# A change to a kernel

A Trainium2 kernel in raw Bass. Each change is traced through the code before it is run; then its result is given, and at the end why.

## The inputs

From the reference program:

~~~python
D_MODEL = 1024
BATCH = 1
SEQ = 256
DEPTH = 2
N_MIXERS = 2
N_A_LAYERS = (DEPTH + 1) // 2
N_B_LAYERS = DEPTH // 2
NORM_EPS = 1e-6
A_WIDTH = 2 * D_MODEL
A_GROUPS = 8
A_CHUNK = 128
A_GROUP_DIM = A_WIDTH // A_GROUPS
B_HEADS = 4
B_KEY_DIM = D_MODEL // 2
B_VAL_DIM = D_MODEL
B_HEAD_K = B_KEY_DIM // B_HEADS
B_HEAD_V = B_VAL_DIM // B_HEADS
B_GATE_RANK = 16
B_GATE_NORM = 16.0
B_CHUNK = 64
B_PROJ = 2 * B_KEY_DIM + 2 * B_VAL_DIM + B_GATE_RANK
P_HEADS = 8
P_NKEYS = 128
P_EXPERTS = P_NKEYS * P_NKEYS
P_QDIM = 256
P_HALF = P_QDIM // 2
P_TOPK = 16
P_BLOCK = 128
kernel_name = "hybrid_gmlp_gla_peer_trunk"
_drawn_inputs = setup_inputs
def setup_inputs(seed: int = 0) -> dict:
    key = jax.random.key(seed)
    ks = jax.random.split(key, 24)
    f32 = jnp.float32
    def nrm(k, shape, scale):
        return jax.random.normal(k, shape, f32) * scale
    return {
        "x": nrm(ks[0], (BATCH, SEQ, D_MODEL), 1.0),
        "norm_mix": 1.0 + nrm(ks[1], (DEPTH, D_MODEL), 0.02),
        "norm_ffn": 1.0 + nrm(ks[2], (DEPTH, D_MODEL), 0.02),
        "final_norm": 1.0 + nrm(ks[3], (D_MODEL,), 0.02),
        "a_w_in": nrm(ks[4], (N_A_LAYERS, D_MODEL, 2 * A_WIDTH), D_MODEL ** -0.5),
        "a_b_in": nrm(ks[5], (N_A_LAYERS, 2 * A_WIDTH), 0.02),
        "a_ln_g": 1.0 + nrm(ks[6], (N_A_LAYERS, A_WIDTH), 0.02),
        "a_ln_b": nrm(ks[7], (N_A_LAYERS, A_WIDTH), 0.02),
        "a_w_s": nrm(ks[8], (N_A_LAYERS, A_GROUPS, A_CHUNK, A_CHUNK), A_CHUNK ** -0.5),
        "a_b_s": 1.0 + nrm(ks[9], (N_A_LAYERS, A_GROUPS, A_CHUNK), 0.02),
        "a_w_out": nrm(ks[10], (N_A_LAYERS, A_WIDTH, D_MODEL), A_WIDTH ** -0.5),
        "b_w_in": nrm(ks[11], (N_B_LAYERS, D_MODEL, B_PROJ), D_MODEL ** -0.5),
        "b_w_g2": nrm(ks[12], (N_B_LAYERS, B_GATE_RANK, B_KEY_DIM), B_GATE_RANK ** -0.5),
        "b_b_g": nrm(ks[13], (N_B_LAYERS, B_KEY_DIM), 0.02),
        "b_norm": 1.0 + nrm(ks[14], (N_B_LAYERS, B_HEAD_V), 0.02),
        "b_w_out": nrm(ks[15], (N_B_LAYERS, B_VAL_DIM, D_MODEL), B_VAL_DIM ** -0.5),
        "p_w_q": nrm(ks[16], (DEPTH, D_MODEL, P_HEADS * P_QDIM), D_MODEL ** -0.5),
        "p_k1": nrm(ks[17], (DEPTH, P_NKEYS, P_HALF), P_HALF ** -0.5),
        "p_k2": nrm(ks[18], (DEPTH, P_NKEYS, P_HALF), P_HALF ** -0.5),
        "p_u": nrm(ks[19], (DEPTH, P_EXPERTS, D_MODEL), D_MODEL ** -0.5),
        "p_v": nrm(ks[20], (DEPTH, P_EXPERTS, D_MODEL), P_HEADS ** -0.5),
    }
def setup_inputs(seed=0):
    import zlib
    import numpy as np
    out = dict(_drawn_inputs(seed))
    spreads = {}
    factors = {'final_norm': 2.986, 'b_b_g': 6.669, 'b_norm': 3.887}
    for name, (base, spread) in spreads.items():
        noise = np.random.default_rng([zlib.crc32(name.encode()), seed]).standard_normal(out[name].shape)
        drawn = base * np.exp(spread * noise) if base else spread * noise
        out[name] = __import__('jax').numpy.asarray(drawn.astype(out[name].dtype))
    for name, factor in factors.items():
        out[name] = (out[name] * factor).astype(out[name].dtype)
    return out
~~~

## The kernel

This version passes the check below. Parts that the changes do not touch are left out, as marked.

~~~python
from contextlib import ExitStack
import numpy as np
import concourse.bass as bass
from concourse import mybir
F32 = mybir.dt.float32
F32R = mybir.dt.float32r
BF16 = mybir.dt.bfloat16
U32 = mybir.dt.uint32
ALU = mybir.AluOpType
ACT = mybir.ActivationFunctionType
AX = mybir.AxisListType
P = 128
D = 1024
KB = D // P
T = 256
TT = T // P
TILE = 1024
BANK = 512
EPS = 1e-6
A_WIDTH = 2048
A_GROUPS = 8
A_GDIM = A_WIDTH // A_GROUPS
A_BLOCKS = 2 * A_WIDTH // TILE
YB = A_WIDTH // P
B_HEADS = 4
B_HK = 128
B_HV = 256
B_KEY = B_HEADS * B_HK
B_RANK = 16
B_LEVELS = 7
P_HEADS = 8
P_ROWS = 2 * P_HEADS
NK = 128
TOPK = 16
PICKS = P_HEADS * TOPK
N_SMALL = 6
GROUP = 4
GROUPS = T // GROUP
TURN_AT = 88
N_LATE = 2 * GROUPS // 4
RAW_SLOTS = 4
SPLIT_SLOTS = 2
LOWEST = -3.0e38
N_AIN = A_BLOCKS * KB
N_AOUT = YB
N_WQ = P_ROWS
N_EXP = NK
N_BQK = 2 * B_KEY // P
N_BRV = 2 * KB
N_BOUT = KB
AIN = 0
AOUT = AIN + N_AIN
WQ = [AOUT + N_AOUT, 0]
UT = [WQ[0] + N_WQ, 0]
VT = [UT[0] + N_EXP, 0]
BQK = VT[0] + N_EXP
BRV = BQK + N_BQK
BOUT = BRV + N_BRV
# ... lines 59 to 61 left out
TILES = VT[1] + N_EXP
def lo_count(n):
    return n + 1 - N_LATE * sum(n >= VT[l] for l in range(2))
def trunk(nc, t, out):
    with ExitStack() as ctx:
        def sb(name, shape, dt=F32):
            return ctx.enter_context(nc.sbuf_tensor(name, shape, dt))
        def sem(name):
            return ctx.enter_context(nc.semaphore(name))
# ... lines 71 to 73 left out
        hT_hi = sb("hT_hi", [P, KB, T], F32R)
        hT_lo = sb("hT_lo", [P, KB, T], F32R)
# ... lines 76 to 85 left out
        rstd = sb("rstd", [P, TT])
        v_sum = sb("v_sum", [P, TT, 2])
        v_mean = sb("v_mean", [P, TT])
        head_sum = sb("head_sum", [P, TT, P_HEADS])
        head_inv = sb("head_inv", [P, TT, P_HEADS])
        def overlay(parts):
            with ExitStack() as own:
                return [own.enter_context(nc.sbuf_tensor(*p)) for p in parts]
# ... lines 94 to 121 left out
        (b_in, ln_g, ln_b, zv, zu, wsT, yT_hi, yT_lo) = overlay([
            ("b_in", [P, 2 * A_WIDTH], F32),
            ("ln_g", [P, A_WIDTH], F32),
            ("ln_b", [P, A_WIDTH], F32),
            ("zv", [P, TT, A_WIDTH], F32),
            ("zu", [P, TT, A_WIDTH], F32),
# ... lines 128 to 162 left out
        psum = ctx.enter_context(nc.psum_tensor("psum", [P, 8, BANK], F32))
        raw_loaded = [sem(f"raw_loaded{s}") for s in range(RAW_SLOTS)]
        hi_ready, lo_ready, tile_used = sem("hi_ready"), sem("lo_ready"), sem("tile_used")
        numbers_ready = sem("numbers_ready")
        consts_loaded = sem("consts_loaded")
        x_loaded = [sem(f"x_loaded{h}") for h in range(TT)]
        gain_loaded = [sem(f"gain_loaded{i}") for i in range(5)]
        small_loaded, w_g_loaded, gla_loaded = sem("small_loaded"), sem("w_g_loaded"), sem("gla_loaded")
        w_g_hi_ready, w_g_lo_ready = sem("w_g_hi_ready"), sem("w_g_lo_ready")
        half_done = [sem(f"half_done{i}") for i in range(5)]
        ws_masked = sem("ws_masked")
        dve_chain, act_chain = sem("dve_chain"), sem("act_chain")
        x_ready = [sem(f"x_ready{i}") for i in range(5)]
        squares = [sem(f"squares{i}") for i in range(5)]
        ms_ready = [sem(f"ms_ready{i}") for i in range(5)]
        rms_ready = [sem(f"rms_ready{i}") for i in range(5)]
        hn_ready = [sem(f"hn_ready{i}") for i in range(5)]
# ... lines 180 to 182 left out
        ain_biased, ain_gelu = sem("ain_biased"), sem("ain_gelu")
        v_centred, v_squares, v_ms, v_std, v_normed = sem("v_centred"), sem("v_squares"), sem("v_ms"), sem("v_std"), sem("v_normed")
# ... lines 185 to 206 left out
        gcum_done, gcum_copied, qk_copied = sem("gcum_done"), sem("gcum_copied"), sem("qk_copied")
        score_zeroed, diff_ready, decay_ready, qk_decayed, level_done, level_kept = (
            sem("score_zeroed"), sem("diff_ready"), sem("decay_ready"), sem("qk_decayed"), sem("level_done"), sem("level_kept"))
        br_copied, br_normed = sem("br_copied"), sem("br_normed")
        bv_copied, sig_done, silu_done, o_done, o_squares, o_ms, o_rms, o_ready, o_turned, oT_hi_ready, oT_lo_ready = (
            sem("bv_copied"), sem("sig_done"), sem("silu_done"), sem("o_done"), sem("o_squares"), sem("o_ms"), sem("o_rms"),
            sem("o_ready"), sem("o_turned"), sem("oT_hi_ready"), sem("oT_lo_ready"))
        stored = sem("stored")
        def bank_pair(b, n=2):
            return psum[:, b:b + n, :].rearrange("p b c -> p (b c)")
        block = ctx.enter_context(nc.Block())
        @block.sync
        def _(sp):
# ... lines 220 to 222 left out
            def load(src, slot):
                sp.dma_start(raw[slot][:, :], src).then_inc(raw_loaded[slot], 16)
            def stage(name, first, start, end, made=lo_ready, offset=None):
                if offset is None:
                    offset = lo_count(first + start - RAW_SLOTS) - (start - RAW_SLOTS)
                with sp.Fori(start // RAW_SLOTS, end // RAW_SLOTS) as i:
                    for s in range(RAW_SLOTS):
                        sp.wait_ge(made, i * RAW_SLOTS + (offset + s - RAW_SLOTS))
                        load(t[name][i * RAW_SLOTS + s], s)
# ... lines 232 to 248 left out
            for h in range(TT):
                sp.wait_ge(hn_ready[4], h + 1)
                sp.dma_start(out[h], hn[:, h, :]).then_inc(stored, 16)
            sp.wait_ge(stored, 16 * TT)
        @block.gpsimd
        def _(pool):
            def load_gain(i, free, count):
                if free is not None:
                    pool.wait_ge(free, count)
                pool.dma_start(gain_row[:, :], t["gains"][i].partition_broadcast(P)).then_inc(gain_loaded[i], 16)
            load_gain(0, None, 0)
            small = [(wsT[:, :, :], t["w_sT"]), (b_sT[:, :], t["b_sT"]),
                     (b_in[:, :], t["b_in"].partition_broadcast(P)),
                     (ln_g[:, :], t["ln_g"].partition_broadcast(P)), (ln_b[:, :], t["ln_b"].partition_broadcast(P)),
                     (keysT[:, :, :, :], t["keysT"])]
            for dst, src in small:
                pool.dma_start(dst, src).then_inc(small_loaded, 16)
            pool.wait_ge(small_loaded, 16 * N_SMALL)
            pool.affine_select(out=wsT[:, :, :], in_=wsT[:, :, :], compare_op=ALU.is_ge, fill=0.0, base=0,
                               pattern=[[0, A_GROUPS], [1, P]], channel_multiplier=-1).then_inc(ws_masked, 1)
            def late_experts(l):
                pool.wait_ge(shifted[l], TT)
                pool.memset(acts[:, N_EXP - N_LATE:N_EXP, :], 1.0).then_inc(ones_ready[l], 1)
                first = UT[l] + N_EXP - N_LATE
                with pool.Fori(0, N_LATE // RAW_SLOTS) as i:
                    for c in range(RAW_SLOTS):
                        pool.wait_ge(hi_ready, i * RAW_SLOTS + (first + c + 1))
                        pool.tensor_tensor(tile_lo[c % SPLIT_SLOTS][:, :], raw[c][:, :], tile_hi[c % SPLIT_SLOTS][:, :].bitcast(F32),
                                           ALU.subtract).then_inc(late_lo_ready[l], 1)
            load_gain(1, hn_ready[0], TT)
            late_experts(0)
            load_gain(2, gmat_done[0], GROUPS)
            pool.wait_ge(x_ready[2], 4)
            pool.dma_start(w_g[:, :, :], t["w_g"]).then_inc(w_g_loaded, 16)
            gla = [(masks[:, :, :], t["masks"]), (w_g2[:, :], t["w_g2"]),
                   (bg_row[:, :], t["b_g"].partition_broadcast(P)), (bnorm_row[:, :], t["b_norm"].partition_broadcast(P))]
            for dst, src in gla:
                pool.dma_start(dst, src).then_inc(gla_loaded, 16)
            pool.memset(score_in[:, :, :], 0.0).then_inc(score_zeroed, 1)
            def diff(L):
                if L >= 3:
                    pool.wait_ge(qk_decayed, L - 2)
                e = ed[L % 2]
                if L == 1:
                    last = gcum[:, :, P - 1:P].broadcast_to([P, B_HEADS, P])
                    pool.tensor_tensor(e[:, :, 0:P], last, gcum[:, :, 0:P], ALU.subtract)
                    pool.tensor_copy(e[:, :, P:T], gcum[:, :, P:T]).then_inc(diff_ready, 1)
                    return
                m = 1 << (L - 2)
                g4 = gcum[:, :, :].rearrange("p h (b w m) -> p (h b) w m", w=2, m=m)
                e4 = e[:, :, :].rearrange("p h (b w m) -> p (h b) w m", w=2, m=m)
                ref = g4[:, :, 0, m - 1:m].broadcast_to([P, B_HEADS * T // (2 * m), m])
                pool.tensor_tensor(e4[:, :, 0, :], ref, g4[:, :, 0, :], ALU.subtract)
                pool.tensor_tensor(e4[:, :, 1, :], g4[:, :, 1, :], ref, ALU.subtract).then_inc(diff_ready, 1)
            pool.wait_ge(gcum_copied, 1)
            for L in range(1, B_LEVELS + 2):
                diff(L)
            pool.wait_ge(sig_done, 1)
            for h in range(TT):
                g3 = br[:, h, :].rearrange("p (g v) -> p g v", g=B_HEADS)
                pool.tensor_tensor(g3, g3, bnorm_row[:, :].unsqueeze(1).broadcast_to([P, B_HEADS, B_HV]), ALU.mult).then_inc(br_normed, 1)
            load_gain(3, hn_ready[2], TT)
            late_experts(1)
            load_gain(4, gmat_done[1], GROUPS)
        @block.scalar
        def _(act):
            def hi(slot, raw_count, used):
                act.wait_ge(raw_loaded[slot], raw_count)
                if used is not None:
                    act.wait_ge(tile_used, used)
                act.activation(tile_hi[slot % SPLIT_SLOTS][:, :], raw[slot][:, :], ACT.Copy).then_inc(hi_ready, 1)
            def hi_at(n):
                hi(n % RAW_SLOTS, 16 * (n // RAW_SLOTS + 1), n - 1 if n >= SPLIT_SLOTS else None)
            def hi_in(i, c, first):
                n = first + c
                hi(n % RAW_SLOTS, i * 16 + 16 * (n // RAW_SLOTS + 1), i * RAW_SLOTS + (n - 1))
            chained = [0]
            def norm(i):
                act.preload_act_table(ACT.Sqrt)
                for h in range(TT):
                    if i == 0:
                        act.wait_ge(x_loaded[h], 16)
                    else:
                        act.wait_ge(x_ready[i], 2 * h + 2)
                    act.activation(hn[:, h, :], x[:, h, :], ACT.Square, accum_out=sumsq[:, h:h + 1]).then_inc(squares[i], 1)
                    act.wait_ge(ms_ready[i], h + 1)
                    act.activation(rms[:, h:h + 1], meansq[:, h:h + 1], ACT.Sqrt).then_inc(rms_ready[i], 1)
                if i == 4:
                    return
                if i == 0:
                    hi_at(0)
                    hi_at(1)
                for b in range(2 * TT):
                    h, half = b // 2, b % 2
                    act.wait_ge(hn_turned[i], b + 1)
                    act.activation(hT_hi[:, 4 * half:4 * half + 4, h * P:(h + 1) * P],
                                   psum[:, 4 + b, :].rearrange("p (a b) -> p a b", a=4), ACT.Copy).then_inc(hT_hi_ready[i], 1)
            norm(0)
            def a_gelu(j):
                for h in range(TT):
                    act.wait_ge(ain_biased, 2 * TT * j + 2 * h + 2)
                    if j < 2:
                        z = zv[:, h, j * TILE:(j + 1) * TILE]
                        act.activation(z, z, ACT.Gelu, accum_out=v_sum[:, h, j:j + 1]).then_inc(ain_gelu, 1)
                    else:
                        z = zu[:, h, (j - 2) * TILE:(j - 1) * TILE]
                        act.activation(z, z, ACT.Gelu).then_inc(ain_gelu, 1)
            for n in range(2, AOUT + 2):
                hi_at(n)
                j = (n - 2) // KB - 1
                if (n - 2) % KB == 0 and 0 <= j < 3:
                    a_gelu(j)
                if n in (2 * KB + 4, 2 * KB + 5):
                    h = n - 2 * KB - 4
                    act.wait_ge(v_centred, h + 1)
                    act.activation(yT_hi[:, 8 * h:8 * h + 8, :].rearrange("p a b -> p (a b)"), zv[:, h, :],
                                   ACT.Square, accum_out=sumsq[:, h:h + 1]).then_inc(v_squares, 1)
                if n == 2 * KB + 7:
                    act.wait_ge(v_ms, 1)
                    act.activation(rms[:, :], meansq[:, :], ACT.Sqrt).then_inc(v_std, 1)
            a_gelu(3)
            for h in range(TT):
                act.wait_ge(y_turned, h + 1)
                for c in range(4):
                    act.activation(yT_hi[:, 4 * c:4 * c + 4, h * P:(h + 1) * P],
                                   psum[:, 4 * h + c, :].rearrange("p (a b) -> p a b", a=4), ACT.Copy).then_inc(yT_hi_ready, 1)
            for n in range(AOUT + 2, WQ[0] + 2):
                hi_at(n)
# ... lines 377 to 388 left out
                def expert_acts(first, last):
                    with act.Fori(first // RAW_SLOTS, last // RAW_SLOTS) as i:
                        for c in range(RAW_SLOTS):
                            hi_in(i, c, UT[l] + 2)
                            act.wait_ge(tile_used, i * RAW_SLOTS + (UT[l] + c + 1))
                            act.activation(acts[:, i * RAW_SLOTS + c, :], psum[:, c, 0:T], ACT.Gelu).then_inc(gelu_done[l], 1)
# ... lines 395 to 405 left out
                def gated_onehots(token0, slot, ready, used):
                    act.wait_ge(equal2_ready[l], ready)
                    if used is not None:
                        act.wait_ge(gmat_done[l], used)
                    for c in range(GROUP):
                        ins = act.activation(onehot2[:, slot, c, :], equal2[:, slot, :, c], ACT.Copy,
                                             scale=picksT[:, 2, bass.ds(token0 + c, 1)])
                    ins.then_inc(onehot2_ready[l], 1)
                def late_tile(i, c, more):
                    k = N_EXP - N_LATE + c
                    act.wait_ge(tile_used, i * RAW_SLOTS + (UT[l] + k + 1))
                    if c >= SPLIT_SLOTS or not (isinstance(i, int) and i == 0):
                        act.wait_ge(late_gated[l], i * RAW_SLOTS + (c - 1))
                    act.activation(gelu_out[:, c % 2, :], psum[:, c, 0:T], ACT.Gelu).then_inc(gelu_done[l], 1)
                    hi_in(i, c, UT[l] + 2 + N_EXP - N_LATE)
                    if more:
                        for b in range(2):
                            g = 2 * c + b + 4
                            gated_onehots(i * (8 * GROUP) + g * GROUP, b, i * 8 + (g + 1), i * 8 + (g - 1))
# ... lines 425 to 434 left out
                def gated_hi(k, slot, used):
                    if used is not None:
                        act.wait_ge(tile_used, used)
                    act.activation(w_hi[slot][:, :], acts[:, k, :], ACT.Copy).then_inc(w_hi_ready[l], 1)
# ... lines 439 to 457 left out
            for n in range(BQK + 2, BRV + 2):
# ... lines 459 to 463 left out
                else:
                    act.activation(gk[:, c - B_HEADS, :], psum[:, c % 4, 0:T], ACT.Copy).then_inc(qk_copied, 1)
                if c == 1:
                    act.wait_ge(z_ready, 1)
                    act.activation(z_tmp[:, :, :], z_la[:, :, :], ACT.Abs).then_inc(la_abs, 1)
                if c == 2:
                    act.wait_ge(la_abs, 1)
                    act.activation(z_tmp[:, :, :], z_tmp[:, :, :], ACT.Exp, scale=-1.0).then_inc(la_exp, 1)
                if c == 3:
                    act.wait_ge(la_exp, 1)
                    act.activation(z_tmp[:, :, :], z_tmp[:, :, :], ACT.Ln, bias=1.0).then_inc(la_ln, 1)
            act.wait_ge(gcum_done, 1)
            act.activation(gcum[:, :, :].rearrange("p a b -> p (a b)"), bank_pair(5), ACT.Copy).then_inc(gcum_copied, 1)
            def decay(L):
                act.wait_ge(diff_ready, L)
                act.activation(ed[L % 2][:, :, :], ed[L % 2][:, :, :], ACT.Exp).then_inc(decay_ready, 1)
            decay(1)
            decay(2)
            for n in range(BRV + 2, BOUT + 2):
# ... lines 483 to 486 left out
                if c in (KB - 1, 2 * KB - 1):
                    dst, copied = (br, br_copied) if c == KB - 1 else (bv, bv_copied)
                    act.wait_ge(tile_used, BRV + c + 1)
                    for b in range(4):
                        act.activation(dst[:, b // 2, (b % 2) * BANK:(b % 2 + 1) * BANK], psum[:, b, :], ACT.Copy).then_inc(copied, 1)
                if c == KB + 5:
                    act.wait_ge(br_copied, 4)
                    act.activation(bsg[:, :, :], br[:, :, :], ACT.Sigmoid).then_inc(sig_done, 1)
            act.preload_act_table(ACT.Sqrt)
            for h in range(TT):
                act.wait_ge(o_done, h + 1)
                for d in range(B_HEADS):
                    ins = act.activation(bo[:, h, d * B_HV:(d + 1) * B_HV], psum[:, 2 * h + d // 2, (d % 2) * B_HV:(d % 2 + 1) * B_HV],
                                         ACT.Square, accum_out=head_ms[:, h, 0, d:d + 1])
                ins.then_inc(o_squares, 1)
                act.wait_ge(o_ms, h + 1)
                act.activation(head_ms[:, h, 2, :], head_ms[:, h, 1, :], ACT.Sqrt).then_inc(o_rms, 1)
            for b in range(2 * TT):
                h, half = b // 2, b % 2
                act.wait_ge(o_turned, b + 1)
                act.activation(hT_hi[:, 4 * half:4 * half + 4, h * P:(h + 1) * P],
                               psum[:, 4 + b, :].rearrange("p (a b) -> p a b", a=4), ACT.Copy).then_inc(oT_hi_ready, 1)
            for n in range(BOUT + 2, WQ[1] + 2):
                hi_at(n)
# ... lines 511 to 513 left out
        def _(dve):
            def lo(slot, ready):
                dve.wait_ge(hi_ready, ready)
                s = slot % SPLIT_SLOTS
                dve.tensor_tensor(tile_lo[s][:, :], raw[slot][:, :], tile_hi[s][:, :].bitcast(F32),
                                  ALU.subtract).then_inc(lo_ready, 1)
            def lo_at(n):
                lo(n % RAW_SLOTS, n + 1)
            def lo_in(i, c, first):
                lo((first + c) % RAW_SLOTS, i * RAW_SLOTS + (first + c + 1))
            chain = [0]
            def did(ins):
                ins.then_inc(dve_chain, 1)
                chain[0] += 1
                return chain[0]
            def after(number):
                dve.wait_ge(dve_chain, number)
            def norm(i):
                for h in range(TT):
                    dve.wait_ge(squares[i], h + 1)
                    dve.tensor_scalar(meansq[:, h:h + 1], sumsq[:, h:h + 1], 1.0 / D, EPS, ALU.mult, ALU.add).then_inc(ms_ready[i], 1)
                    dve.wait_ge(rms_ready[i], h + 1)
                    after(did(dve.reciprocal(rstd[:, h:h + 1], rms[:, h:h + 1])))
                    dve.wait_ge(gain_loaded[i], 16)
                    dve.scalar_tensor_tensor(hn[:, h, :], x[:, h, :], rstd[:, h:h + 1], gain_row[:, :], ALU.mult, ALU.mult).then_inc(hn_ready[i], 1)
                if i == 4:
                    return
                if i == 0:
                    lo_at(0)
                    lo_at(1)
                for b in range(2 * TT):
                    h, half = b // 2, b % 2
                    dve.wait_ge(hT_hi_ready[i], b + 1)
                    place = (slice(None), slice(4 * half, 4 * half + 4), slice(h * P, (h + 1) * P))
                    dve.tensor_tensor(hT_lo[place], psum[:, 4 + b, :].rearrange("p (a b) -> p a b", a=4),
                                      hT_hi[place].bitcast(F32), ALU.subtract).then_inc(hT_lo_ready[i], 1)
            def add_to_x(i, first_bank, last_tile):
                for b in range(4):
                    if b == 0:
                        dve.wait_ge(half_done[i], 1)
                    if b == 2:
                        dve.wait_ge(tile_used, last_tile + 1)
                    part = x[:, b // 2, (b % 2) * BANK:(b % 2 + 1) * BANK]
                    dve.tensor_tensor(part, psum[:, first_bank + b, :], part, ALU.add).then_inc(x_ready[i], 1)
            for h in range(TT):
                dve.wait_ge(x_loaded[h], 16)
            dve.wait_ge(consts_loaded, 16)
            norm(0)
            dve.tensor_copy(numbers16[:, :, :], iota.unsqueeze(2).broadcast_to([P, P, GROUP])).then_inc(numbers_ready, 1)
            dve.wait_ge(small_loaded, 16 * N_SMALL)
            def a_bias(j):
                dve.wait_ge(tile_used, (j + 1) * KB)
                for b in range(4):
                    h, cols = b // 2, (j % 2) * TILE + (b % 2) * BANK
                    z = zv if j < 2 else zu
                    dve.tensor_tensor(z[:, h, cols:cols + BANK], psum[:, 4 * (j % 2) + b, :],
                                      b_in[:, j * TILE + (b % 2) * BANK:j * TILE + (b % 2 + 1) * BANK], ALU.add).then_inc(ain_biased, 1)
            for n in range(2, AOUT + 2):
                lo_at(n)
                if (n - 1) % KB == 0 and n > KB:
                    a_bias((n - 1) // KB - 1)
                step = n - 2 * KB
                if step == 3:
                    dve.wait_ge(ain_gelu, 4)
                    after(did(dve.tensor_tensor(v_mean[:, :], v_sum[:, :, 0], v_sum[:, :, 1], ALU.add)))
                    after(did(dve.tensor_scalar(v_mean[:, :], v_mean[:, :], 1.0 / A_WIDTH, None, ALU.mult)))
                    for h in range(TT):
                        dve.tensor_scalar(zv[:, h, :], zv[:, h, :], v_mean[:, h:h + 1], None, ALU.subtract).then_inc(v_centred, 1)
                if step == 6:
                    dve.wait_ge(v_squares, TT)
                    dve.tensor_scalar(meansq[:, :], sumsq[:, :], 1.0 / A_WIDTH, EPS, ALU.mult, ALU.add).then_inc(v_ms, 1)
                if step == 8:
                    dve.wait_ge(v_std, 1)
                    after(did(dve.reciprocal(rstd[:, :], rms[:, :])))
                if step in (10, 12):
                    h = (step - 10) // 2
                    normed_v = did(dve.scalar_tensor_tensor(zv[:, h, :], zv[:, h, :], rstd[:, h:h + 1], ln_g[:, :], ALU.mult, ALU.mult))
                if step in (11, 13):
                    h = (step - 11) // 2
                    after(normed_v)
                    dve.tensor_tensor(zv[:, h, :], zv[:, h, :], ln_b[:, :], ALU.add).then_inc(v_normed, 1)
            dve.wait_ge(ain_gelu, 8)
            for h in range(TT):
                dve.wait_ge(sv_done, h + 1)
                for g in range(A_GROUPS):
                    u = zu[:, h, g * A_GDIM:(g + 1) * A_GDIM]
                    bank, col = 4 * h + g // 2, (g % 2) * A_GDIM
                    dve.scalar_tensor_tensor(u, psum[:, bank, col:col + A_GDIM], b_sT[:, g:g + 1], u,
                                             ALU.add, ALU.mult).then_inc(y_ready, 1)
            for h in range(TT):
                for c in range(4):
# ... lines 605 to 702 left out
                def onehot(token0, slot):
                    rows = iota.unsqueeze(1).broadcast_to([P, GROUP, P])
                    number = picksT[:, 0, bass.ds(token0, GROUP)].unsqueeze(2).broadcast_to([P, GROUP, P])
                    dve.tensor_tensor(onehot1[:, slot, :, :], rows, number, ALU.is_equal).then_inc(onehot1_ready[l], 1)
                def gate(token0, c, done):
                    dve.wait_ge(gmat_done[l], done)
                    a = acts[:, :, bass.ds(token0, GROUP)].rearrange("p i t -> p t i")
                    dve.tensor_tensor(a, psum[:, 4 + c % 4, :].rearrange("p (t i) -> p t i", t=GROUP), a, ALU.mult).then_inc(gated[l], 1)
                def equal(token0, slot, read):
                    if read is not None:
                        dve.wait_ge(onehot2_ready[l], read)
                    number = picks16[:, bass.ds(token0, GROUP)].unsqueeze(1).broadcast_to([P, P, GROUP])
                    dve.tensor_tensor(equal2[:, slot, :, :], numbers16[:, :, :], number, ALU.is_equal).then_inc(equal2_ready[l], 1)
# ... lines 716 to 748 left out
                def gated_lo(k, slot, ready):
                    dve.wait_ge(w_hi_ready[l], ready)
                    dve.tensor_tensor(w_lo[slot][:, :], acts[:, k, :], w_hi[slot][:, :].bitcast(F32), ALU.subtract).then_inc(w_lo_ready[l], 1)
# ... lines 752 to 781 left out
            def decayed(L):
                dve.wait_ge(decay_ready, L)
                if L >= 3:
                    dve.wait_ge(level_done, L - 1)
                dve.tensor_tensor(qe[L % 2][:, :, :], gq[:, :, :], ed[L % 2][:, :, :], ALU.mult)
                dve.tensor_tensor(ke[L % 2][:, :, :], gk[:, :, :], ed[L % 2][:, :, :], ALU.mult).then_inc(qk_decayed, 1)
            def keep(L):
                dve.wait_ge(level_done, L + 1)
                if L > 0:
                    dve.wait_ge(level_kept, L)
                if L == 1:
                    dve.tensor_copy(score_x[:, :, :].rearrange("p a b -> p (a b)"), psum[:, 6, :]).then_inc(level_kept, 1)
                    return
                mask = masks[:, B_LEVELS if L == 0 else L - 2, :].unsqueeze(1).broadcast_to([P, B_HEADS * TT, P])
                dve.copy_predicated(score_in[:, :, :], mask,
                                    bank_pair(4 + 2 * (L % 2)).rearrange("p (a b) -> p a b", b=P)).then_inc(level_kept, 1)
            dve.wait_ge(gla_loaded, 16 * 4)
            dve.wait_ge(score_zeroed, 1)
            dve.wait_ge(qk_copied, 2 * B_HEADS)
            decayed(1)
            levels = B_LEVELS + 2
            for n in range(BRV + 2, BOUT + 2):
                lo_at(n)
                c = n - 2 - BRV
                if c % 2 == 0 and c // 2 + 2 < levels:
                    decayed(c // 2 + 2)
                if c % 2 == 1:
                    keep(c // 2)
            for h in range(TT):
                dve.wait_ge(br_normed, h + 1)
                dve.tensor_tensor(br[:, h, :], br[:, h, :], bsg[:, h, :], ALU.mult).then_inc(silu_done, 1)
            keep(levels - 1)
            dve.wait_ge(silu_done, TT)
            for h in range(TT):
                dve.wait_ge(o_squares, h + 1)
                dve.tensor_scalar(head_ms[:, h, 1, :], head_ms[:, h, 0, :], 1.0 / B_HV, EPS, ALU.mult, ALU.add).then_inc(o_ms, 1)
                dve.wait_ge(o_rms, h + 1)
                after(did(dve.reciprocal(head_ms[:, h, 3, :], head_ms[:, h, 2, :])))
                for d in range(B_HEADS):
                    cols = slice(d * B_HV, (d + 1) * B_HV)
                    dve.scalar_tensor_tensor(bo[:, h, cols], psum[:, 2 * h + d // 2, (d % 2) * B_HV:(d % 2 + 1) * B_HV],
                                             head_ms[:, h, 3, d:d + 1], br[:, h, cols], ALU.mult, ALU.mult).then_inc(o_ready, 1)
            for b in range(2 * TT):
                h, half = b // 2, b % 2
# ... lines 826 to 836 left out
        def _(pe):
            def product(o, a, b, start=False, stop=False):
                return pe.matmul(o, a, b, start=start, stop=stop, skip_group_check=True)
            def stationary_tile(slot, ready, bank, rest_ready, hT_lo_wait=None):
# ... lines 841 to 843 left out
                for kb in range(KB):
                    w = w_h[:, kb * P:(kb + 1) * P]
                    product(o, w, hT_hi[:, kb, :], start=kb == 0)
                    if hT_lo_wait is None:
                        product(o, w, hT_lo[:, kb, :])
                if hT_lo_wait is not None:
                    pe.wait_ge(*hT_lo_wait)
                    for kb in range(KB):
                        product(o, w_h[:, kb * P:(kb + 1) * P], hT_lo[:, kb, :])
                pe.wait_ge(*rest_ready)
                for kb in range(KB):
                    ins = product(o, w_l[:, kb * P:(kb + 1) * P], hT_hi[:, kb, :], stop=kb == KB - 1)
                ins.then_inc(tile_used, 1)
            def moving_tile(slot, ready, rest_ready, first_bank, a_hi, a_lo, start, stop, a_lo_ready=None, half=None):
                pe.wait_ge(hi_ready, ready)
                if half is not None:
                    pe.wait_ge(*(a_lo_ready or (hi_ready, ready)))
                    for h in range(TT):
                        cols = slice(h * P, (h + 1) * P)
                        for a, w in ((a_hi, tile_hi), (a_lo, tile_hi), (a_hi, tile_lo)):
                            if w is tile_lo:
                                pe.wait_ge(lo_ready, rest_ready)
                            for d in range(2):
                                ins = product(psum[:, first_bank + 2 * h + d, :], a[:, cols], w[slot][:, d * BANK:(d + 1) * BANK],
                                              stop=w is tile_lo)
                        ins.then_inc(half if h == 0 else tile_used, 1)
                    return
                for a, first in ((a_hi, start), (a_lo, False)):
                    if a is a_lo and a_lo_ready is not None:
                        pe.wait_ge(*a_lo_ready)
                    for h in range(TT):
                        cols = slice(h * P, (h + 1) * P)
                        for d in range(2):
                            product(psum[:, first_bank + 2 * h + d, :], a[:, cols], tile_hi[slot][:, d * BANK:(d + 1) * BANK], start=first)
                pe.wait_ge(lo_ready, rest_ready)
                for h in range(TT):
                    cols = slice(h * P, (h + 1) * P)
                    for d in range(2):
                        ins = product(psum[:, first_bank + 2 * h + d, :], a_hi[:, cols], tile_lo[slot][:, d * BANK:(d + 1) * BANK], stop=stop)
                ins.then_inc(tile_used, 1)
            def turn(src, first_bank, blocks):
                for b in range(blocks):
                    ins = pe.transpose(psum[:, first_bank + b // 4, (b % 4) * P:(b % 4 + 1) * P], src[:, b * P:(b + 1) * P], ident)
                return ins
            def norm(i):
                for h in range(TT):
                    pe.wait_ge(hn_ready[i], h + 1)
                    for half in range(2):
                        turn(hn[:, h, half * BANK:(half + 1) * BANK], 4 + 2 * h + half, KB // 2).then_inc(hn_turned[i], 1)
                pe.wait_ge(hT_hi_ready[i], 2 * TT)
# ... lines 894 to 939 left out
                def expert_tile(i, c, rest=None):
                    pe.wait_ge(gelu_done[l], i * RAW_SLOTS + (c + 1 - RAW_SLOTS))
                    stationary_tile(c % 2, i * RAW_SLOTS + (UT[l] + c + 1), c,
                                    rest or (lo_ready, i * RAW_SLOTS + lo_count(UT[l] + c)))
# ... lines 944 to 956 left out
                def gate_matrices(g, ready, bank_out):
                    pe.wait_ge(onehot1_ready[l], ready)
                    pe.wait_ge(onehot2_ready[l], ready)
                    if bank_out is not None:
                        pe.wait_ge(gated[l], bank_out)
                    for c in range(GROUP):
                        ins = product(psum[:, 4 + g % 4, c * P:(c + 1) * P], onehot1[:, g % 2, c, :], onehot2[:, g % 2, c, :],
                                      start=True, stop=True)
                    ins.then_inc(gmat_done[l], 1)
# ... lines 966 to 975 left out
                def value_tile(slot, ready, rest_ready, k, start, stop, half=None):
                    pe.wait_ge(w_hi_ready[l], k + 1)
                    moving_tile(slot, ready, rest_ready, 4, w_hi[slot], w_lo[slot], start, stop, (w_lo_ready[l], k + 1), half)
# ... lines 979 to 998 left out
            for c in range(N_BQK):
                n = BQK + c
                if c >= 4:
                    pe.wait_ge(qk_copied, c - 3)
                stationary_tile(n % 2, n + 1, c % 4, (lo_ready, lo_count(n)))
                if c == 0:
                    pe.wait_ge(glr_copied, 1)
                    for h in range(TT):
                        product(psum[:, 5 + h, :], g_lrT[:, h * P:(h + 1) * P], w_g2[:, :], start=True, stop=True).then_inc(la_done, 1)
                if c == 6:
                    pe.wait_ge(la_ready, 1)
                    for d in range(B_HEADS):
                        for h in range(TT):
                            ins = product(psum[:, 5 + d // 2, (d % 2) * T + h * P:(d % 2) * T + (h + 1) * P],
                                          z_la[:, h, d * B_HK:(d + 1) * B_HK], tri16, start=True, stop=True)
                    ins.then_inc(gcum_done, 1)
            def level(L):
                q, k = (gq, gk) if L == 0 else (qe[L % 2], ke[L % 2])
                if L == 0:
                    pe.wait_ge(qk_copied, 2 * B_HEADS)
                else:
                    pe.wait_ge(qk_decayed, L)
                if L == 1:
                    pe.wait_ge(gcum_copied, 1)
                if L >= 2:
                    pe.wait_ge(level_kept, L - 1)
                first = 4 + 2 * (L % 2)
                for d in range(B_HEADS):
                    if L == 1:
                        ins = product(psum[:, first, d * P:(d + 1) * P], k[:, d, 0:P], q[:, d, P:T], start=True, stop=True)
                        continue
                    for h in range(TT):
                        c = TT * d + h
                        ins = product(psum[:, first + c // 4, (c % 4) * P:(c % 4 + 1) * P], k[:, d, h * P:(h + 1) * P],
                                      q[:, d, h * P:(h + 1) * P], start=True, stop=True)
                ins.then_inc(level_done, 1)
            for c in range(N_BRV):
                n = BRV + c
                if c == 0:
                    pe.wait_ge(qk_copied, 2 * B_HEADS)
                    pe.wait_ge(gcum_copied, 1)
                    level(0)
                if c == KB:
                    pe.wait_ge(br_copied, 4)
                kb = c % KB
                moving_tile(n % 2, n + 1, lo_count(n), 0, hT_hi[:, kb, :], hT_lo[:, kb, :], kb == 0, kb == KB - 1)
                if c % 2 == 1:
                    level(c // 2 + 1)
            pe.wait_ge(level_kept, B_LEVELS + 2)
            pe.wait_ge(bv_copied, 4)
            for h in range(TT):
                for d in range(B_HEADS):
                    o = psum[:, 2 * h + d // 2, (d % 2) * B_HV:(d % 2 + 1) * B_HV]
# ... lines 1052 to 1067 left out
    def moving(w, blocks):
        kb = w.shape[0] // P
        return w.reshape(kb, P, blocks, TILE).transpose(2, 0, 1, 3).reshape(blocks * kb, P, TILE)
    def stationary(w):
        n = w.shape[1] // P
        return w.reshape(KB, P, n, P).transpose(2, 1, 0, 3).reshape(n, P, TILE)
# ... lines 1074 to 1103 left out
def kernel(**inputs):
    import concourse.bacc as bacc
    from concourse.bass_utils import run_bass_kernel_spmd
    arrays = _layout(inputs)
    nc = bacc.Bacc("TRN2", target_bir_lowering=False, num_devices=1)
    t = {k: nc.dram_tensor(f"in_{k}", v.shape, mybir.dt.from_np(v.dtype), kind="ExternalInput").ap() for k, v in arrays.items()}
    out = nc.dram_tensor("out_0", (TT, P, D), F32, kind="ExternalOutput").ap()
    trunk(nc, t, out)
    r = run_bass_kernel_spmd(nc, [{f"in_{k}": v for k, v in arrays.items()}], core_ids=[0])
    return r.results[0]["out_0"].reshape(1, T, D)
~~~

## The check

Each version is built for the chip and then run in the instruction-level simulator with its race detector on. The run must end, and the outputs must be finite and agree with the reference within bounds. A version can fail by a data race, a semaphore race, a deadlock, NaN or inf, wrong values, a read of memory that it has not written, or a refusal by the build. The simulator fills memory that was never written with NaN and refuses most reads of bytes that still belong to an earlier tile.

## Change 1, to the kernel above

~~~diff
--- before.py
+++ after.py
@@ -33,7 +33,7 @@
 NK = 128
 TOPK = 16
 PICKS = P_HEADS * TOPK
-N_SMALL = 6
+N_SMALL = 5
 GROUP = 4
 GROUPS = T // GROUP
 TURN_AT = 88
@@ -167,6 +167,8 @@
         consts_loaded = sem("consts_loaded")
         x_loaded = [sem(f"x_loaded{h}") for h in range(TT)]
         gain_loaded = [sem(f"gain_loaded{i}") for i in range(5)]
+        b_in_loaded = [sem(f"b_in_loaded{k}") for k in range(2)]
+        v_scaled = sem("v_scaled")
         small_loaded, w_g_loaded, gla_loaded = sem("small_loaded"), sem("w_g_loaded"), sem("gla_loaded")
         w_g_hi_ready, w_g_lo_ready = sem("w_g_hi_ready"), sem("w_g_lo_ready")
         half_done = [sem(f"half_done{i}") for i in range(5)]
@@ -257,8 +259,11 @@
                     pool.wait_ge(free, count)
                 pool.dma_start(gain_row[:, :], t["gains"][i].partition_broadcast(P)).then_inc(gain_loaded[i], 16)
             load_gain(0, None, 0)
+            pool.wait_ge(hn_ready[0], 1)
+            pool.dma_start(b_in[:, 0:A_WIDTH], t["b_in"][0:A_WIDTH].partition_broadcast(P)).then_inc(b_in_loaded[0], 16)
+            pool.wait_ge(hi_ready, 8)
+            pool.dma_start(b_in[:, A_WIDTH:], t["b_in"][A_WIDTH:].partition_broadcast(P)).then_inc(b_in_loaded[1], 16)
             small = [(wsT[:, :, :], t["w_sT"]), (b_sT[:, :], t["b_sT"]),
-                     (b_in[:, :], t["b_in"].partition_broadcast(P)),
                      (ln_g[:, :], t["ln_g"].partition_broadcast(P)), (ln_b[:, :], t["ln_b"].partition_broadcast(P)),
                      (keysT[:, :, :, :], t["keysT"])]
             for dst, src in small:
@@ -275,6 +280,9 @@
                         pool.wait_ge(hi_ready, i * RAW_SLOTS + (first + c + 1))
                         pool.tensor_tensor(tile_lo[c % SPLIT_SLOTS][:, :], raw[c][:, :], tile_hi[c % SPLIT_SLOTS][:, :].bitcast(F32),
                                            ALU.subtract).then_inc(late_lo_ready[l], 1)
+            for h in range(TT):
+                pool.wait_ge(v_scaled, h + 1)
+                pool.tensor_tensor(zv[:, h, :], zv[:, h, :], ln_b[:, :], ALU.add).then_inc(v_normed, 1)
             load_gain(1, hn_ready[0], TT)
             late_experts(0)
             load_gain(2, gmat_done[0], GROUPS)
@@ -303,10 +311,11 @@
             pool.wait_ge(gcum_copied, 1)
             for L in range(1, B_LEVELS + 2):
                 diff(L)
-            pool.wait_ge(sig_done, 1)
+            pool.wait_ge(br_copied, 4)
             for h in range(TT):
                 g3 = br[:, h, :].rearrange("p (g v) -> p g v", g=B_HEADS)
-                pool.tensor_tensor(g3, g3, bnorm_row[:, :].unsqueeze(1).broadcast_to([P, B_HEADS, B_HV]), ALU.mult).then_inc(br_normed, 1)
+                o3 = bo[:, h, :].rearrange("p (g v) -> p g v", g=B_HEADS)
+                pool.tensor_tensor(o3, g3, bnorm_row[:, :].unsqueeze(1).broadcast_to([P, B_HEADS, B_HV]), ALU.mult).then_inc(br_normed, 1)
             load_gain(3, hn_ready[2], TT)
             late_experts(1)
             load_gain(4, gmat_done[1], GROUPS)
@@ -344,29 +353,29 @@
                     act.activation(hT_hi[:, 4 * half:4 * half + 4, h * P:(h + 1) * P],
                                    psum[:, 4 + b, :].rearrange("p (a b) -> p a b", a=4), ACT.Copy).then_inc(hT_hi_ready[i], 1)
             norm(0)
-            def a_gelu(j):
-                for h in range(TT):
-                    act.wait_ge(ain_biased, 2 * TT * j + 2 * h + 2)
-                    if j < 2:
-                        z = zv[:, h, j * TILE:(j + 1) * TILE]
-                        act.activation(z, z, ACT.Gelu, accum_out=v_sum[:, h, j:j + 1]).then_inc(ain_gelu, 1)
-                    else:
-                        z = zu[:, h, (j - 2) * TILE:(j - 1) * TILE]
-                        act.activation(z, z, ACT.Gelu).then_inc(ain_gelu, 1)
+            def a_gelu(j, h):
+                act.wait_ge(ain_biased, 2 * TT * j + 2 * h + 2)
+                if j < 2:
+                    z = zv[:, h, j * TILE:(j + 1) * TILE]
+                    act.activation(z, z, ACT.Gelu, accum_out=v_sum[:, h, j:j + 1]).then_inc(ain_gelu, 1)
+                else:
+                    z = zu[:, h, (j - 2) * TILE:(j - 1) * TILE]
+                    act.activation(z, z, ACT.Gelu).then_inc(ain_gelu, 1)
             for n in range(2, AOUT + 2):
                 hi_at(n)
-                j = (n - 2) // KB - 1
-                if (n - 2) % KB == 0 and 0 <= j < 3:
-                    a_gelu(j)
-                if n in (2 * KB + 4, 2 * KB + 5):
-                    h = n - 2 * KB - 4
+                j, k = (n - 2) // KB - 1, (n - 2) % KB
+                if k in (1, 2) and 0 <= j < 3:
+                    a_gelu(j, k - 1)
+                if n in (2 * KB + 6, 2 * KB + 7):
+                    h = n - 2 * KB - 6
                     act.wait_ge(v_centred, h + 1)
                     act.activation(yT_hi[:, 8 * h:8 * h + 8, :].rearrange("p a b -> p (a b)"), zv[:, h, :],
                                    ACT.Square, accum_out=sumsq[:, h:h + 1]).then_inc(v_squares, 1)
-                if n == 2 * KB + 7:
+                if n == 2 * KB + 9:
                     act.wait_ge(v_ms, 1)
                     act.activation(rms[:, :], meansq[:, :], ACT.Sqrt).then_inc(v_std, 1)
-            a_gelu(3)
+            for h in range(TT):
+                a_gelu(3, h)
             for h in range(TT):
                 act.wait_ge(y_turned, h + 1)
                 for c in range(4):
@@ -473,7 +482,7 @@
                     act.wait_ge(la_exp, 1)
                     act.activation(z_tmp[:, :, :], z_tmp[:, :, :], ACT.Ln, bias=1.0).then_inc(la_ln, 1)
             act.wait_ge(gcum_done, 1)
-            act.activation(gcum[:, :, :].rearrange("p a b -> p (a b)"), bank_pair(5), ACT.Copy).then_inc(gcum_copied, 1)
+            act.activation(gcum[:, :, :].rearrange("p a b -> p (a b)"), bank_pair(6), ACT.Copy).then_inc(gcum_copied, 1)
             def decay(L):
                 act.wait_ge(diff_ready, L)
                 act.activation(ed[L % 2][:, :, :], ed[L % 2][:, :, :], ACT.Exp).then_inc(decay_ready, 1)
@@ -494,6 +503,7 @@
                     act.activation(bsg[:, :, :], br[:, :, :], ACT.Sigmoid).then_inc(sig_done, 1)
             act.preload_act_table(ACT.Sqrt)
             for h in range(TT):
+                act.wait_ge(silu_done, h + 1)
                 act.wait_ge(o_done, h + 1)
                 for d in range(B_HEADS):
                     ins = act.activation(bo[:, h, d * B_HV:(d + 1) * B_HV], psum[:, 2 * h + d // 2, (d % 2) * B_HV:(d % 2 + 1) * B_HV],
@@ -560,9 +570,9 @@
             dve.wait_ge(consts_loaded, 16)
             norm(0)
             dve.tensor_copy(numbers16[:, :, :], iota.unsqueeze(2).broadcast_to([P, P, GROUP])).then_inc(numbers_ready, 1)
-            dve.wait_ge(small_loaded, 16 * N_SMALL)
             def a_bias(j):
                 dve.wait_ge(tile_used, (j + 1) * KB)
+                dve.wait_ge(b_in_loaded[j // 2], 16)
                 for b in range(4):
                     h, cols = b // 2, (j % 2) * TILE + (b % 2) * BANK
                     z = zv if j < 2 else zu
@@ -573,25 +583,23 @@
                 if (n - 1) % KB == 0 and n > KB:
                     a_bias((n - 1) // KB - 1)
                 step = n - 2 * KB
-                if step == 3:
+                if step == 4:
                     dve.wait_ge(ain_gelu, 4)
                     after(did(dve.tensor_tensor(v_mean[:, :], v_sum[:, :, 0], v_sum[:, :, 1], ALU.add)))
                     after(did(dve.tensor_scalar(v_mean[:, :], v_mean[:, :], 1.0 / A_WIDTH, None, ALU.mult)))
-                    for h in range(TT):
-                        dve.tensor_scalar(zv[:, h, :], zv[:, h, :], v_mean[:, h:h + 1], None, ALU.subtract).then_inc(v_centred, 1)
-                if step == 6:
+                if step in (5, 6):
+                    h = step - 5
+                    dve.tensor_scalar(zv[:, h, :], zv[:, h, :], v_mean[:, h:h + 1], None, ALU.subtract).then_inc(v_centred, 1)
+                if step == 9:
                     dve.wait_ge(v_squares, TT)
                     dve.tensor_scalar(meansq[:, :], sumsq[:, :], 1.0 / A_WIDTH, EPS, ALU.mult, ALU.add).then_inc(v_ms, 1)
-                if step == 8:
+                if step == 10:
                     dve.wait_ge(v_std, 1)
+                    dve.wait_ge(small_loaded, 16 * N_SMALL)
                     after(did(dve.reciprocal(rstd[:, :], rms[:, :])))
-                if step in (10, 12):
-                    h = (step - 10) // 2
-                    normed_v = did(dve.scalar_tensor_tensor(zv[:, h, :], zv[:, h, :], rstd[:, h:h + 1], ln_g[:, :], ALU.mult, ALU.mult))
-                if step in (11, 13):
-                    h = (step - 11) // 2
-                    after(normed_v)
-                    dve.tensor_tensor(zv[:, h, :], zv[:, h, :], ln_b[:, :], ALU.add).then_inc(v_normed, 1)
+                if step in (11, 12):
+                    h = step - 11
+                    dve.scalar_tensor_tensor(zv[:, h, :], zv[:, h, :], rstd[:, h:h + 1], ln_g[:, :], ALU.mult, ALU.mult).then_inc(v_scaled, 1)
             dve.wait_ge(ain_gelu, 8)
             for h in range(TT):
                 dve.wait_ge(sv_done, h + 1)
@@ -807,9 +815,11 @@
                     decayed(c // 2 + 2)
                 if c % 2 == 1:
                     keep(c // 2)
-            for h in range(TT):
-                dve.wait_ge(br_normed, h + 1)
-                dve.tensor_tensor(br[:, h, :], br[:, h, :], bsg[:, h, :], ALU.mult).then_inc(silu_done, 1)
+                if c >= 2 * KB - 2:
+                    h = c - (2 * KB - 2)
+                    dve.wait_ge(br_normed, h + 1)
+                    dve.wait_ge(sig_done, 1)
+                    dve.tensor_tensor(br[:, h, :], bo[:, h, :], bsg[:, h, :], ALU.mult).then_inc(silu_done, 1)
             keep(levels - 1)
             dve.wait_ge(silu_done, TT)
             for h in range(TT):
@@ -1009,7 +1019,7 @@
                     pe.wait_ge(la_ready, 1)
                     for d in range(B_HEADS):
                         for h in range(TT):
-                            ins = product(psum[:, 5 + d // 2, (d % 2) * T + h * P:(d % 2) * T + (h + 1) * P],
+                            ins = product(psum[:, 6 + d // 2, (d % 2) * T + h * P:(d % 2) * T + (h + 1) * P],
                                           z_la[:, h, d * B_HK:(d + 1) * B_HK], tri16, start=True, stop=True)
                     ins.then_inc(gcum_done, 1)
             def level(L):
@@ -1034,14 +1044,14 @@
                 ins.then_inc(level_done, 1)
             for c in range(N_BRV):
                 n = BRV + c
-                if c == 0:
-                    pe.wait_ge(qk_copied, 2 * B_HEADS)
-                    pe.wait_ge(gcum_copied, 1)
-                    level(0)
+                if c < 4:
+                    pe.wait_ge(qk_copied, N_BQK - 3 + c)
                 if c == KB:
                     pe.wait_ge(br_copied, 4)
                 kb = c % KB
                 moving_tile(n % 2, n + 1, lo_count(n), 0, hT_hi[:, kb, :], hT_lo[:, kb, :], kb == 0, kb == KB - 1)
+                if c == 0:
+                    level(0)
                 if c % 2 == 1:
                     level(c // 2 + 1)
             pe.wait_ge(level_kept, B_LEVELS + 2)
~~~

### Trace

1. Diff, hunk by hunk.
 - `N_SMALL` goes from 6 to 5.
 - New semaphores: `b_in_loaded[0..1]`, `v_scaled`.
 - Pool: `b_in` leaves `small` and becomes two half loads, the first behind `hn_ready[0]` 1, the second behind `hi_ready` 8.
 - Pool: the `ln_b` add on `zv` comes here, waiting on `v_scaled` and incrementing `v_normed`.
 - Pool: the `bnorm_row` product is written to `bo` instead of `br`; its wait is `br_copied` 4 instead of `sig_done` 1.
 - ACT: `a_gelu(j, h)` is split over two trips; the squares and the Sqrt move two trips later.
 - ACT: the `gcum` copy reads banks 6-7 instead of 5-6.
 - ACT: a `silu_done` wait precedes the squares into `bo`.
 - DVE: the `small_loaded` wait moves to step 10, `a_bias` gains `b_in_loaded`, and the layer-norm steps are shifted.
 - DVE: the `silu` product moves into trips c = 14, 15 and reads `bo`.
 - PE: the `gcum` products write banks 6-7.
 - PE: before the `BRV` tiles, waits on `qk_copied` 8 and `gcum_copied` 1 become `qk_copied` 5, 6, 7, 8 for c = 0..3, and `level(0)` follows the first tile.

2. Small loads. `small` now holds wsT, b_sT, ln_g, ln_b and keysT, which is five, so 16 * 5 = 80 is the full count and only the total is waited for. Each half of `b_in` has its own semaphore, waited at 16. `a_bias(0)` and `a_bias(1)` read columns 0..2047 (half 0), `a_bias(2)` and `a_bias(3)` columns 2048..4095 (half 1): `j // 2` matches.

3. Can Pool's `hi_ready` 8 block? ACT reaches hi of tile 7 with `tile_used` 6, and tiles 0..5 need no bias. `a_bias(0)` runs at n = 9 and needs half 0 only, which waits on `hn_ready[0]` 1, set in `norm(0)`. The gain load precedes that. No cycle arises.

4. Layer norm on ACT and DVE, by n. KB = 8, so step = n - 16.
 - `a_bias(1)` runs at n = 17. ACT calls `a_gelu(1, 0)` at n = 19 and `a_gelu(1, 1)` at n = 20, after `hi_at(20)`. DVE at n = 20 needs `hi_ready` 21, then `ain_gelu` 4: both come.
 - Centring: n = 21, 22. ACT squares: n = 22, 23, after `hi_at(22)` and `hi_at(23)`. `hi_at(23)` needs `tile_used` 22, so lo of tile 21, which DVE issues before its first centring. DVE at n = 22 needs `hi_ready` 23, issued before the ACT wait for `v_centred` 1.
 - n = 25: DVE does `a_bias(2)`, then `v_ms`; ACT's wait for `v_ms` follows `hi_at(25)`. n = 26: `v_std`.
 - The scale at steps 11 and 12 reads `rstd` behind `after(did(...))`, and `zv` behind `v_squares` 2, which follows `v_centred` 2. `ln_g` is covered by `small_loaded` at step 10. Nothing blocks.

5. The `ln_b` add on Pool. Does the read of `zv[:, h, :]` follow the DVE write? `v_scaled` h + 1 sits on that write, with increments from one engine in order. `ln_b` is covered by Pool's own `small_loaded` wait. SBUF operands only, so the bar on PSUM for Pool is met. `v_normed` still ends at 2. The `affine_select` before it needs nothing from the DVE scale.

6. `bo` as product buffer. Pool reads `br` after `br_copied` 4; ACT's Sigmoid reads `br` too, and two reads do not conflict. DVE writes `br[:, h, :]` after `br_normed` h + 1 and `sig_done` 1, hence after both reads. ACT's Square overwrites `bo[:, h]` only after `silu_done` h + 1, which follows the DVE read. `sig_done` comes at ACT c = 13 and DVE asks at c = 14: no cycle. Whether the storage of `bo` holds another live buffer that early rests on left-out overlay lines.

7. `gcum` banks. PE writes 6 + d // 2, so 6 and 7, and ACT reads `bank_pair(6)`: agreement. The `la` products occupied 5 and 6; `la_ready` stands before the `gcum` products. `level(0)` writes banks 4 and 5, no longer holding `gcum`, so its lost `gcum_copied` wait is harmless there; `level(1)` writes bank 6 and has its own `gcum_copied` wait. `level(0)` also keeps `qk_copied` 8 inside.

8. The staggered waits before the `BRV` tiles. N_BQK = 8. `stationary_tile(n % 2, n + 1, c % 4, ...)` puts tile c into bank c % 4, so q/k tiles 4, 5, 6, 7 rest in banks 0, 1, 2, 3. ACT copies them with `psum[:, c % 4, 0:T]`, incrementing `qk_copied`. A count of 5 means tiles 0..4 are copied: only bank 0 is known free.
 What does the first `BRV` tile write? `moving_tile(n % 2, n + 1, lo_count(n), 0, ...)` loops h in 0..1 and d in 0..1 into `psum[:, first_bank + 2 * h + d, :]`: banks 0, 1, 2 and 3, all in the c = 0 call, with `start=True`. The waits 6, 7, 8 come before calls c = 1, 2, 3, after those banks are already overwritten.

9. Could another wait in `moving_tile` close it? Before its first products it has only `pe.wait_ge(hi_ready, ready)` with ready = BRV + 1. ACT issues hi of tile BRV in the trip n = BRV of `for n in range(BQK + 2, BRV + 2)`, which is c = 6. The copy of tile 7 (bank 3) belongs to the trip n = BRV + 1, c = 7, hence after that increment. Lines 459 to 463 are left out, but any order within a trip leaves copy 7 after it; with hi first, as in the other `for n` loops, copy 6 (bank 2) follows too.
 The lo wait comes after both hi passes and needs only DVE's lo of tile BRV, which waits for `hi_ready` BRV + 1. `level(0)`'s `qk_copied` 8 comes after the tile. ACT's wait for tile 7 being used orders copy 7 after its own producer, not before the next PE writer.

10. Concretely: with `hi_ready` at BRV + 1 and `qk_copied` at 5 or more, PE starts on banks 0-3. ACT still has hi of tile BRV + 1 (1024 columns) and the copy of tile 7 from bank 3 ahead. PE's write to bank 3 and that ACT read touch the same columns 0..255 with no order. The Trainium skill's PSUM page says that TensorE writing and ScalarE reading one bank × quadrant together is a collision, not arbitrated. The result would also be wrong in `gk` for the last head if the PE wins.

11. Weighing. Steps 2 to 7 close on printed lines, apart from the unseen overlay placement of `bo`. Step 9 leaves an unordered write and read of bank 3 in every build of this code; the race detector meets it before output values are compared. No wait cycle is seen ahead of it. The forecast is a data race on PSUM bank 3 (and probably 2) at the first `BRV` tile.

Verdict before the run: it fails with a data race (chance of passing: 4 in 100).

### Result

The version failed with a data race.

~~~text
PsumBankConflict: PSUM bank conflict (core 0): PE WRITE(psum) and the earlier Activation READ(psum) both use PSUM bank 2, partitions 0-31, and nothing orders them: the earlier instruction is Activation instruction #924 and engine PE is only synchronized with Activation instructions through #923.
Prior Instruction I-1949 : ACT Activation wait:S[tile_used]>=327 out=[dt.float32@gk_set+512:[[1024, 128], [1, 256]]] in=[dt.float32@psum_set+1024:[[4096, 128], [1, 256]], 0, 1, 0] func=ActivationFunctionType.Copy  update:S[qk_copied]++1
Current Instruction I-7945 :  PE Matmult out=[dt.float32@psum_set+1024:[[4096, 128], [1, 512]]] in=[dt.float32r@tile_hi0_set:[[1024, 128], [1, 512]], dt.float32r@hT_hi_set+128:[[2048, 128], [1, 128]]] start_tensor_calc=True stop_tensor_calc=False tile_size=(128, 128) tile_position=(0, 0) 
~~~

## Trying a fix

Steps 8 and 9 found it. The ACT read #924 (`tile_used` 327, `gk_set+512`) is the copy of q/k tile 6. The PE write at `psum_set+1024`, `hT_hi_set+128` is h = 1, d = 0 of call c = 0. That call needs `qk_copied` 8 first.

~~~diff
--- before.py
+++ after.py
@@ -1045,6 +1045,6 @@
             for c in range(N_BRV):
                 n = BRV + c
-                if c < 4:
-                    pe.wait_ge(qk_copied, N_BQK - 3 + c)
+                if c == 0:
+                    pe.wait_ge(qk_copied, N_BQK)
                 if c == KB:
                     pe.wait_ge(br_copied, 4)
~~~

Count 8 places every q/k copy before the first write to banks 0-3. The copies, and what stands before them in ACT's queue, need from PE, directly or through the other engines, only work that it has already issued, so the wait closes no cycle. `level(0)` stays behind the tile and `gcum` stays in banks 6-7. The remaining risk is a hidden fault: Pool's early write to `bo`, whose overlay placement is not printed. The later waits on `br_normed`, `sig_done` and `silu_done` show no cycle on the printed lines, so a pass is likely. Chance of passing: 85 in 100.

The patched version passed the check.

The run confirms that `qk_copied` 8 before the first `BRV` tile orders the q/k copies, and that the early write to `bo` passes the check; it tests no hunk alone, and the patched version was not run on a chip. The fault is cured with more order than needed: banks 0, 1 and 2 are free at 5, 6 and 7. The staggered start is given up; the dropped `gcum_copied` wait and the later `level(0)` stay.

## Why change 1 failed

A wait must cover every bank that the next instructions write before another wait, unless another wait already orders that bank's reader. `moving_tile` with first bank 0 writes `psum[:, first_bank + 2 * h + d, :]`, four banks in one call, so the counts 7 and 8, placed before calls c = 2 and c = 3, come too late for banks 2 and 3. The copies out of banks 0 and 1 stand in ACT's queue before hi of tile BRV, so that call's `hi_ready` wait already orders them. Before the change, the full wait on `qk_copied`, 2 * `B_HEADS`, ahead of `level(0)` protected them.

A chip is exposed too: the PSUM page states that a TensorE write and a ScalarE read of one bank × quadrant at once are not arbitrated and return wrong data; whether they overlap in time was not run.

The trace in hindsight. Steps 8 to 10 decided it. Step 9 hedged the order within a trip, with hi first, "copy 6 (bank 2) follows too"; the message, naming bank 2 and the copy just beyond the synchronized instruction, settles that in favour of hi first. Steps 10 and 11 put bank 3 foremost and bank 2 as probable; bank 2 was reported, being met first in the order h = 1, d = 0. Step 6 left the overlay placement of `bo` open; the patched version keeps the same use of `bo` and passes, which settles that doubt for the check. Step 11 is too broad in saying that steps 2 to 7 otherwise close on printed lines: step 7 also rests on `la_ready`, whose increment is in left-out lines.

To carry over. When one wait on a full count is split into staggered counts, set each count against the first instruction that writes each bank, not against the call: inside a call that fills several PSUM banks, each count must come before the first write to its bank, unless another wait already orders that bank's reader; otherwise the full count must come before the call.
